# A change to a kernel

A Trainium2 kernel in raw Bass for eight cores. Each change is traced through the code before it is run; then its result is given, and at the end why.

## The inputs

From the reference program:

~~~python
D_MODEL = 1024
BATCH = 1
SEQ = 512
DEPTH = 1
CHUNK = 64
EPS = 1e-6
NEG_INF = -1e30
SSD_EXPAND = 2
D_SSD = SSD_EXPAND * D_MODEL
SSD_HEAD_DIM = 64
SSD_HEADS = D_SSD // SSD_HEAD_DIM
SSD_GROUPS = 4
SSD_STATE = 128
CONV_K = 4
CONV_DIM = D_SSD + 2 * SSD_GROUPS * SSD_STATE
ATTN_HEAD_DIM = 64
ATTN_HEADS = D_MODEL // ATTN_HEAD_DIM
ATTN_KV_HEADS = 4
ROPE_DIM = ATTN_HEAD_DIM // 4
ROPE_THETA = 500000.0
IDX_HEADS = 8
IDX_DIM = 64
DSA_MAX_TOPK = 256
QBLOCK = 128
IN_SIZES = (D_SSD, CONV_DIM, SSD_HEADS,
            ATTN_HEADS * ATTN_HEAD_DIM, ATTN_KV_HEADS * ATTN_HEAD_DIM, ATTN_KV_HEADS * ATTN_HEAD_DIM,
            IDX_HEADS * IDX_DIM, IDX_DIM, IDX_HEADS,
            D_MODEL, D_MODEL)
IN_DIM = sum(IN_SIZES)
PEER_HEADS = 8
PEER_TOPK = 16
N_KEYS = 128
N_EXPERTS = N_KEYS * N_KEYS
PEER_DKEY = 128
PEER_BLOCK = 128
kernel_name = "hybrid_ssd_dsa_peer_adaln_block"
~~~

The reference program's inputs, by name, type and shape, before any split over the cores:

~~~text
x: float32 [1, 512, 1024]
c: float32 [1, 1024]
positions: int32 [1, 512]
w_ada: float32 [1, 1024, 6144]
b_ada: float32 [1, 6144]
g_norm1: float32 [1, 1024]
g_norm2: float32 [1, 1024]
w_in: float32 [1, 1024, 9320]
conv_w: float32 [1, 4, 3072]
conv_b: float32 [1, 3072]
dt_bias: float32 [1, 32]
a_log: float32 [1, 32]
d_skip: float32 [1, 32]
g_ssd: float32 [1, 2048]
q_norm_g: float32 [1, 64]
k_norm_g: float32 [1, 64]
w_ssd_br: float32 [1, 2048, 1024]
w_attn_br: float32 [1, 1024, 1024]
w_out: float32 [1, 1024, 1024]
w_peer_q: float32 [1, 1024, 1024]
peer_subkeys: float32 [1, 8, 2, 128, 64]
peer_u: float32 [1, 16384, 1024]
peer_v: float32 [1, 16384, 1024]
~~~

## The kernel

This version passes the check below. Parts that the changes do not touch are left out, as marked.

~~~python
from contextlib import ExitStack
from itertools import islice
import numpy as np
import concourse.bass as bass
from concourse import mybir
P = 128
CORES = 8
T, D = 512, 1024
OWN = T // CORES
OWN0 = T - OWN
NT, NK = T // P, D // P
EPS = 1e-6
# ... lines 13 to 20 left out
HH = AH // 2
# ... lines 22 to 25 left out
PH, PK, NKEYS = 8, 16, 128
QH = PH // 2
# ... lines 28 to 30 left out
CW = 512
# ... lines 32 to 51 left out
def unit_names():
# ... lines 53 to 63 left out
    u += [("out", 4 * n + j) for n, j in OUT_UNITS] + [("pq", j) for j in range(8)]
# ... lines 65 to 80 left out
class Steps:
# ... lines 82 to 87 left out
    def wait(self, behind=0):
        if self.n > behind:
            self.eng.wait_ge(self.sem, self.n - behind)
def build(nc, A):
# ... lines 92 to 95 left out
    def at(name, shape, kb, dt=F):
        return nc.alloc_sbuf_tensor_at(name, shape, dt, offset=BASE + int(kb * KB))
# ... lines 98 to 106 left out
    ident, ones, tri, after = const("ident", [P, P]), const("ones", [P, P]), const("tri", [P, P]), const("after", [P, P])
    fold = const("fold", [P, P])
# ... lines 109 to 126 left out
    sm = const("sm", [P, 96])
# ... lines 128 to 133 left out
    xdec = at("xdec", [P, NT, CW], 85)
    btok = at("btok", [P, NT, SSD_G, SSD_N], 101)
    bT = at("bT", [P, SSD_G, T], 109)
    cacc, xsl = at("cacc", [P, 2, T], 93), at("xsl", [P, 2, T], 97)
    yT = at("yT", [P, NY, OWN], 125)
    rows1 = at("rows1", [P, 2, CW], 129)
    gt1, sh2 = rows1[:, 0], rows1[:, 1]
    whi = at("whi", [P, 2, UW], 117, R)
    wlo = [at("wlo0", [P, UW], 137, R), at("wlo1", [P, UW], 145, R)]
    ada = at("ada", [P, UW], 133)
    st = at("st", [P, CW], 141)
    mT = at("mT", [P, SSD_H, OWN], 149)
    kk = at("kk", [P, NT, KVH + 1, DH], 157)
    qq = at("qq", [P, HH + IH // 2, DH], 162)
    vt = at("vt", [P, NT, KVH * DH], 165)
    kT = at("kT", [P, 2, T], 169)
    kiT = at("kiT", [P, T], 175)
    qT = at("qT", [P, HH // 2, P], 173)
    qiT = at("qiT", [P, 2, P], 177)
    mb = at("mb", [P, T], 180)
    y = at("y", [P, D_SSD // 2], 182)
    z = at("z", [P, D_SSD // 2], 186)
    rr = at("rr", [P, SSD_H, OWN], 182)
    gs, ga = at("gs", [P, CW], 190), at("ga", [P, CW], 192)
    attn = at("attn", [P, HH * DH], 194)
    ctok = at("ctok", [P, CW], 192)
    cacC = at("cacC", [P, SSD_G, OWN], 190)
    adz = at("adz", [P, 2 * NT - 1, SSD_H], 143)
    cC = at("cC", [P, SSD_G, OWN], 206)
    cbm = at("cbm", [P, SSD_G, OWN], 192)
    hsq = at("hsq", [P, NT * KVH + HH, DH], 196)
    rot = at("rot", [P, 4, 32, ROT], 202)
    spl = at("spl", [P, 4, P], 141)
    rl = at("rl", [P, 4, T], 149)
    sco, work = at("sco", [P, T], 196), at("work", [P, T], 198)
    selm, eqm, cum = at("selm", [P, T], 200), at("eqm", [P, T], 202), at("cum", [P, T], 204)
    pm, pexp, pts = at("pm", [P, 2, T], 196), at("pexp", [P, 2, T], 200), at("pts", [P, 2, NT, P], 109)
    ytmp, ysq = at("ytmp", [P, CW], 204), at("ysq", [P, CW], 204)
    rows2 = at("rows2", [P, 4, CW], 157)
    sc2, gt2, g2, xh = (rows2[:, i] for i in range(4))
    attnT = at("attnT", [P, 4, P], 194)
    side = [at("side1", [P, UW], 175), side0, at("side2", [P, UW], 113)]
# ... lines 176 to 181 stand in the diff
    h2 = at("h2", [P, D], 186)
    cand, eqa = at("cand", [P, PK, PK], 190), at("eqa", [P, PK, PK], 191)
    v8, i8 = at("v8", [P, QH, 2, PK], 193), at("i8", [P, QH, 2, PK], 193.5, U32)
    if8 = at("if8", [P, QH, 2, PK], 197.5)
    sv, ci = at("sv", [P, QH, PK], 194.25), at("ci", [P, QH, PK], 194.5, U32)
    cab, cabf = at("cab", [P, 2, 8], 194.75, U32), at("cabf", [P, 2, 8], 195)
    sel, idxf = at("sel", [P, 2, 8], 195.25), at("idxf", [P, SLOTS], 195.5)
    idx = at("idx", [P, SLOTS], 196, U32)
    gsm = at("gsm", [P, QH, 4], 196.25)
    gex, dots, gel, coef = (at(n, [P, SLOTS], 196.5 + 0.25 * i) for i, n in enumerate(("gex", "dots", "gel", "coef")))
    place = at("place", [P, 8, OWN], 198)
    outh = at("outh", [P, CW], 200)
    row_kb = [4 * i for i in range(8)] + [85 + 4 * i for i in range(11)] + [32 + 4 * i for i in range(RING)]
    rows = [at(f"row{i}", [P, D], kb) for i, kb in enumerate(row_kb)]
    NB, OVER_RING = len(row_kb), len(row_kb) - RING
    ctx = ExitStack()
    with ctx:
        bank = [ctx.enter_context(nc.psum_tensor(f"bank{i}", [P, 512], F)) for i in range(8)]
        def sem(name):
            return ctx.enter_context(nc.semaphore(name))
        unit_in = [sem(f"unit_in{i}") for i in range(RING)]
        row_in = [sem(f"row_in{i}") for i in range(NB)]
        c_in, x_in, subk_in = sem("c_in"), [sem(f"x_in{i}") for i in range(NK // 2)], sem("subk_in")
        first_in, small_in = sem("first_in"), sem("small_in")
        unit_used, ada_used = sem("unit_used"), sem("ada_used")
        act_step, dve_step, pool_step = sem("act_step"), sem("dve_step"), sem("pool_step")
        consts_made, cond_done, mod_mm, mod_out = sem("consts_made"), sem("cond_done"), sem("mod_mm"), sem("mod_out")
        ada_out, x_scaled = sem("ada_out"), sem("x_scaled")
        kv_hi, kv_lo = sem("kv_hi"), sem("kv_lo")
        late_in, row_mm, row_out, row_added = sem("late_in"), sem("row_mm"), sem("row_out"), sem("row_added")
        row_scaled, h_hi = sem("row_scaled"), sem("h_hi")
        h_lo, w_hi, w_lo = sem("h_lo"), sem("w_hi"), sem("w_lo")
        sq_done, sq_pair, ssq_done, mean_done = sem("sq_done"), sem("sq_pair"), sem("ssq_done"), sem("mean_done")
        root_done, h_ready = sem("root_done"), sem("h_ready")
        kv_done, kv_out, small_done, small_out = sem("kv_done"), sem("kv_out"), sem("small_done"), sem("small_out")
        qi_done, qi_out, q_done, q_out = sem("qi_done"), sem("qi_out"), sem("q_done"), sem("q_out")
        rope_arg, rope_done, k_ready, q_ready = sem("rope_arg"), sem("rope_done"), sem("k_ready"), sem("q_ready")
        sp_dve, sp_act, ad_done = sem("sp_dve"), sem("sp_act"), sem("ad_done")
        c_done, c_first, c_conv, c_ready = sem("c_done"), sem("c_first"), sem("c_conv"), sem("c_ready")
        tile_done, tile_first, conv_done, silu_done = sem("tile_done"), sem("tile_first"), sem("conv_done"), sem("silu_done")
        suf_done, suf_exp, seg_done, seg_exp = sem("suf_done"), sem("suf_exp"), sem("seg_done"), sem("seg_exp")
        cb_done, m_done, w_done = sem("cb_done"), sem("m_done"), sem("w_done")
# ... lines 224 to 231 left out
        brs_done, bra_done, mg_done, quarters_done = sem("brs_done"), sem("bra_done"), sem("mg_done"), sem("quarters_done")
        quarters_out = sem("quarters_out")
        o_done, x1_done, x1_sq, ss2_done = sem("o_done"), sem("x1_done"), sem("x1_sq"), sem("ss2_done")
        h2_done, h2f_done, h2_out = sem("h2_done"), sem("h2f_done"), sem("h2_out")
        pq_done, pq_out, pqt_done, pqt_out = sem("pq_done"), sem("pq_out"), sem("pqt_done"), sem("pqt_out")
        sc_done, sc_out = sem("sc_done"), sem("sc_out")
        idx_ready, side_in, gexp_done, dot_done = sem("idx_ready"), sem("side_in"), sem("gexp_done"), sem("dot_done")
# ... lines 239 to 259 left out
        def lo_hi(t, h):
            return t[64 * h:64 * h + 64]
        @block.sync
        def _(sp):
# ... lines 264 to 294 left out
            for i in range(early, len(UNITS)):
# ... lines 296 to 307 left out
                if UNITS[i] == ("pq", 0):
                    sp.wait_ge(y_out, SSD_G)
                    sp.dma_start(subk[:], A["subkeys"].rearrange("p (h n) -> p h n", n=NKEYS)).then_inc(subk_in, 16)
# ... lines 311 to 315 left out
        def _(pool):
            step = Steps(pool, pool_step)
            for t, v in ((eps, EPS), (ident, 0.0), (ones, 1.0), (tri, 1.0), (after, 1.0), (fold, 0.0)):
                step(pool.memset(t[:], v))
            step(pool.iota(iota16[:], [[1, PK]], base=0, channel_multiplier=0, allow_small_or_imprecise_dtypes=True))
            step.wait()
# ... lines 322 to 327 left out
            for off in (0, 64, -64):
                step.wait()
                step(pool.affine_select(out=fold[:], in_=fold[:], compare_op=ALU.not_equal, fill=1.0, base=off,
                                        pattern=[[-1, P]], channel_multiplier=1))
            step.wait()
            pool.sem_inc(consts_made, 1)
# ... lines 334 to 353 left out
            for n, (table, s) in enumerate(GATHERS):
                if table == "U" and s % 8 == 0:
                    pool.wait_ge(idx_ready, s // 8 + 1)
                if n == OVER_RING:
                    pool.wait_ge(pq_done, QH)
# ... lines 359 to 368 left out
        def _(act):
# ... lines 370 to 377 left out
            step(act.activation(sm[:, 95:96], eps[:], ACT.Sqrt))
            act.wait_ge(ssq_done, 1)
            act.activation(rms[:, 0], bank[7][:], ACT.Sqrt, scale=1.0 / D, bias=eps[:]).then_inc(root_done, 1)
            def high_part(u):
# ... lines 382 to 389 left out
                act.activation(whi[:, m % 2], unit(u), ACT.Copy).then_inc(w_hi, 1)
            tile_unit = list(SPLIT)
            def kv_high(j):
# ... lines 393 to 395 left out
                act.activation(whi[:, j % 2], unit(("kv", j)), ACT.Copy).then_inc(kv_hi, 1)
            for n in range(NK // 2):
                act.wait_ge(ada_used, 4 * n + 4)
                act.activation(acc[:, n % 2], bank[5 + n % 2][:, 0:AC // 2], ACT.Copy).then_inc(ada_out, 1)
                if n == 0:
                    kv_high(0)
                else:
                    act.wait_ge(mod_out, n + 1)
                    for k in (2 * n, 2 * n + 1):
                        act.activation(xT[:, k], xT[:, k], ACT.Copy, scale=a1[:, k:k + 1]).then_inc(x_scaled, 1)
                for k in (2 * n, 2 * n + 1):
                    act.wait_ge(h_ready, k + 1)
                    act.activation(hTh[:, k], xT[:, k], ACT.Copy).then_inc(h_hi, 1)
                if n + 1 < NK // 2:
                    kv_high(n + 1)
            act.activation(h_last[:], xT[:, :, T - P:], ACT.Copy).then_inc(h_hi, 1)
            high_part(tile_unit[0])
            for t in range(NT):
                act.wait_ge(kv_done, NK // 2 + t)
                act.activation(kk[:, t, 0:KVH].rearrange("p h d -> p (h d)"), bank[t][:, 0:256], ACT.Copy).then_inc(kv_out, 1)
                act.activation(vt[:, t], bank[t][:, 256:512], ACT.Copy).then_inc(kv_out, 1)
# ... lines 417 to 421 left out
            act.activation(sm[:, 32:48], sm[:, 0:16], ACT.Sqrt).then_inc(root_done, 1)
            sm4 = bank[4][:, 0:NT * 96].rearrange("p (t c) -> p t c", t=NT)
            act.wait_ge(small_done, 1)
            act.activation(kk[:, :, KVH], sm4[:, :, SSD_H:96], ACT.Copy).then_inc(small_out, 1)
            act.activation(dt[:], sm4[:, :, 0:SSD_H], ACT.Copy).then_inc(small_out, 1)
            act.wait_ge(qi_done, 1)
            act.activation(qq[:, HH:].rearrange("p h d -> p (h d)"), bank[5][:, 0:256], ACT.Copy).then_inc(qi_out, 1)
            act.activation(wi[:], bank[5][:, 256:260], ACT.Copy, scale=float(IH ** -0.5)).then_inc(qi_out, 1)
# ... lines 430 to 450 left out
            def tp_evac(n):
                act.wait_ge(tp_done, n + 1)
                w = 256 if n == 4 else 512
                act.activation(tp_dst[n], bank[TP_BANK[n]][:, 0:w], ACT.Copy).then_inc(tp_out, 1)
# ... lines 455 to 459 left out
            act.activation(qq[:, 0:HH].rearrange("p h d -> p (h d)"), bank[6][:], ACT.Copy).then_inc(q_out, 1)
            act.wait_ge(mean_done, 2)
            act.activation(sm[:, 48:56], sm[:, 16:24], ACT.Sqrt).then_inc(root_done, 1)
            first_tap(1)
            act.wait_ge(c_done, 1)
            act.activation(ctok[:], bank[3][:], ACT.Copy).then_inc(c_first, 1)
# ... lines 466 to 485 left out
            for h in range(2):
                act.activation(lo_hi(eacs, h), lo_hi(bank[3], h)[:, 96 + 16 * h:112 + 16 * h], ACT.Exp).then_inc(suf_exp, 1)
            silu(3)
            def scaled_row(j):
                if j % NK:
                    wait_unit(act, ("row", j))
                    act.activation(unit(("row", j)), unit(("row", j)), ACT.Copy, scale=cT[:, j % NK:j % NK + 1]).then_inc(row_scaled, 1)
# ... lines 493 to 498 left out
            def state_copy(g):
# ... lines 500 to 502 left out
                act.activation(st[:], bank[5][:], ACT.Copy).then_inc(st_out, 1)
            def y_square(g):
# ... lines 505 to 508 left out
                act.activation(ysq[p0], y[p0, CW * (g % 2):CW * (g % 2) + CW], ACT.Square,
                               accum_out=sm[p0, 64 + g:65 + g]).then_inc(ysq_done, 1)
            def y_sqrt(g):
                p0 = slice(64 * (g // 2), 64 * (g // 2) + 64)
                act.wait_ge(ysq_done, g + 1)
                act.activation(sm[p0, 72 + g:73 + g], sm[p0, 64 + g:65 + g], ACT.Sqrt, scale=1.0 / CW, bias=eps[p0]).then_inc(root_done, 1)
            def y_transposed(g):
                act.wait_ge(yt_done, g + 1)
                act.activation(yT[:, 4 * g:4 * g + 4].rearrange("p j t -> p (j t)"), bank[6][:, 0:256], ACT.Copy).then_inc(yt_out, 1)
            def own_product(i):
                dst = (z[:, 0:CW], z[:, CW:], gs[:], ga[:])[i]
                act.wait_ge(own_done, i + 1)
                act.activation(dst, bank[3][:], ACT.Silu if i < 2 else ACT.Sigmoid).then_inc(own_out, 1)
            for t in range(NY):
                a = t - ATTN0
                if 0 <= a < HH:
                    act.wait_ge(negmax, a + 1)
                    if a >= 2:
                        act.wait_ge(pt_done, a - 1)
                    act.activation(pexp[:, a % 2], pm[:, a % 2], ACT.Exp, bias=sm[:, 16 + a:17 + a],
                                   accum_out=sm[:, 24 + a:25 + a]).then_inc(exp_done, 1)
                if a == HH + 1:
                    act.wait_ge(quarters_done, 1)
                    act.activation(attnT[:].rearrange("p j c -> p (j c)"), bank[4][:], ACT.Copy).then_inc(quarters_out, 1)
                if t and t % 4 == 0:
                    own_product(t // 4 - 1)
                if t >= 6 and t % 4 == 2:
                    y_square((t - 6) // 4)
                first_tap(4 + t)
                if t == 1:
                    for n in range(5, 9):
                        tp_evac(n)
                if 0 <= a < HH:
                    act.wait_ge(pt_done, a + 1)
                    if a >= 2:
                        act.wait_ge(pv_done, a - 1)
                    act.activation(pts[:, a % 2].rearrange("p t c -> p (t c)"), bank[4][:], ACT.Copy).then_inc(pt_out, 1)
                if t >= 5 and t % 4 == 1:
                    state_copy((t - 5) // 4)
                silu(4 + t)
                for j in range(2 * t + 2, min(2 * t + 4, 4 * NK)):
                    scaled_row(j)
                if t >= 6 and t % 4 == 2:
                    y_sqrt((t - 6) // 4)
                if t >= 7 and t % 4 == 3:
                    y_transposed((t - 7) // 4)
            own_product(3)
            state_copy(3)
            y_square(3)
            y_sqrt(3)
            y_transposed(3)
            for i in range(2):
# ... lines 561 to 581 stand in the diff
                if j == 1:
                    act.wait_ge(h2f_done, 1)
                    for h in range(2):
                        act.activation(h2[:, CW * h:CW * h + CW], bank[h][:], ACT.Copy).then_inc(h2_out, 1)
            def best_exp(j):
                act.wait_ge(idx_ready, 2 * j + 2)
                act.activation(gex[:, PK * j:PK * j + PK], sv[:, j], ACT.Exp, bias=gsm[:, j, 0:1],
                               accum_out=gsm[:, j, 1:2]).then_inc(gexp_done, 1)
            def gelu(j):
                act.wait_ge(dot_done, PK * j + PK)
                act.activation(gel[:, PK * j:PK * j + PK], dots[:, PK * j:PK * j + PK], ACT.Gelu).then_inc(gelu_done, 1)
            def places(j):
                act.wait_ge(coef_done, j + 1)
                for s in range(PK * j, PK * j + PK):
                    if s >= 8:
                        act.wait_ge(row_used, s - 7)
                    act.activation(place[:, s % 8], fold[:, 0:OWN], ACT.Copy, scale=coef[:, s:s + 1]).then_inc(placed, 1)
            best_exp(0)
            best_exp(1)
            for j in range(QH):
                gelu(j)
                if j + 2 < QH:
                    best_exp(j + 2)
                places(j)
        @block.vector
        def _(dve):
            step = Steps(dve, dve_step)
            def do(ins):
                step(ins)
                step.wait()
            def normalise(k):
                step(dve.tensor_tensor(xT[:, k], xT[:, k], rms[:, 1], ALU.mult))
            def kv_low(j):
                dve.wait_ge(kv_hi, j + 1)
                dve.tensor_tensor(wlo[j % 2][:], unit(("kv", j)), whi[:, j % 2].bitcast(F), ALU.subtract).then_inc(kv_lo, 1)
            def h_tiles(n):
                ks = slice(2 * n, 2 * n + 2)
                tp = bank[5 + n % 2][:, AC // 2:].rearrange("p (i f k c) -> p f k i c", i=2, f=2, k=2)[:, :, :, :, 0]
                dve.wait_ge(mod_mm, n + 1)
                do(dve.tensor_tensor(part[:], tp[:, 0], bada[:, ks], ALU.add))
                do(dve.tensor_tensor(mod[:, ks], tp[:, 1], part[:], ALU.add))
                do(dve.scalar_tensor_tensor(a1[:, ks], mod[:, ks, 1], 1.0, g1[:, ks], ALU.add, ALU.mult))
                dve.sem_inc(mod_out, 1)
                def shifted(k):
# ... lines 626 to 661 left out
            step.wait()
# ... lines 663 to 673 left out
            dve.sem_inc(rope_arg, 2)
            NKH = NT * KVH
            def head_norm(blocks, c0, n, gain):
# ... lines 677 to 679 left out
                step.wait()
                do(dve.tensor_reduce(sm[:, c0:c0 + n], hsq[:, c0:c0 + n], AX.X, ALU.add))
                do(dve.tensor_scalar(sm[:, c0:c0 + n], sm[:, c0:c0 + n], 1.0 / DH, EPS, ALU.mult, ALU.add))
                dve.sem_inc(mean_done, 1)
                dve.wait_ge(root_done, 2 if c0 == 0 else 3)
                do(dve.reciprocal(sm[:, c0:c0 + n], sm[:, 32 + c0:32 + c0 + n]))
                for x3, c in blocks:
                    m = x3.shape[1]
                    step(dve.tensor_tensor(x3, x3, sm[:, c:c + m].unsqueeze(2).to_broadcast([P, m, DH]), ALU.mult))
                step.wait()
                for x3, c in blocks:
                    step(dve.tensor_tensor(x3, x3, gain[:].unsqueeze(1).to_broadcast([P, x3.shape[1], DH]), ALU.mult))
                step.wait()
            def rope(blocks):
# ... lines 694 to 699 left out
                step.wait()
# ... lines 701 to 704 left out
                step.wait()
# ... lines 706 to 710 left out
            dve.sem_inc(k_ready, 1)
# ... lines 712 to 719 left out
            dve.sem_inc(sp_dve, 1)
# ... lines 721 to 731 left out
            dve.sem_inc(ad_done, 1)
# ... lines 733 to 744 left out
            def index_scores():
# ... lines 746 to 752 left out
                dve.sem_inc(ixs_done, 1)
            def index_mask():
                dve.wait_ge(fold_done, 1)
                do(dve.tensor_tensor(sco[:], bank[6][:], mask[:], ALU.mult))
                dve.sem_inc(ixm_done, 1)
# ... lines 758 to 761 left out
            def top_rounds(a, b):
                for r in range(a, b):
                    o = slice(8 * r, 8 * r + 8)
                    if r == 0:
                        for h in range(2):
                            c = slice(h * T // 2, h * T // 2 + T // 2)
                            step(dve.max(lo_hi(best, h)[:, o], lo_hi(sco, h)[:, c]))
                        step.wait()
                        for h in range(2):
                            c = slice(h * T // 2, h * T // 2 + T // 2)
                            step(dve.match_replace(lo_hi(keys, h), lo_hi(best, h)[:, o], lo_hi(sco, h)[:, c], -3e38))
                        step.wait()
# ... lines 774 to 777 left out
            def threshold():
                for h in range(2):
                    step(dve.tensor_copy(lo_hi(other, h), lo_hi(best, 1 - h)[:, ::-1]))
                step.wait()
                do(dve.tensor_tensor(other[:, 1:], best[:, 0:TOPK - 1], other[:, 1:], ALU.min))
                do(dve.tensor_reduce(sm[:, 7:8], work[:, T // 2 + TOPK - 1:], AX.X, ALU.max))
            def select():
                do(dve.tensor_scalar(selm[:], sco[:], sm[:, 7:8], 0.0, ALU.is_gt, ALU.add, accum_out=sm[:, 8:9]))
                do(dve.tensor_scalar(eqm[:], sco[:], sm[:, 7:8], None, ALU.is_equal))
                do(dve.tensor_tensor_scan(cum[:], eqm[:], eqm[:], 0.0, ALU.add, ALU.max))
                do(dve.tensor_scalar(sm[:, 9:10], sm[:, 8:9], -1.0, float(TOPK), ALU.mult, ALU.add))
            def select_rest():
                do(dve.scalar_tensor_tensor(cum[:], cum[:], sm[:, 9:10], eqm[:], ALU.is_le, ALU.mult))
# ... lines 791 to 802 left out
            dve.sem_inc(q_ready, 1)
# ... lines 804 to 824 left out
            step.wait()
            dve.sem_inc(w_done, 1)
# ... lines 827 to 834 left out
            def state_in(n):
# ... lines 836 to 849 left out
                step.wait()
                dve.sem_inc(xt_out, 1)
            def group(g):
                p0 = slice(64 * (g // 2), 64 * (g // 2) + 64)
                return p0, slice(CW * (g % 2), CW * (g % 2) + CW), [sm[p0, c + g:c + g + 1] for c in (64, 68, 72, 76)]
            def y_in(g):
# ... lines 856 to 862 left out
                dve.sem_inc(y_out, 1)
# ... lines 864 to 871 left out
            def attention_out():
                dve.wait_ge(exp_done, HH)
                do(dve.reciprocal(sm[:, 32:40], sm[:, 24:32]))
                dve.wait_ge(pv_done, HH)
                dve.tensor_tensor(attn[:].rearrange("p (e j d) -> p e j d", e=2, j=4), bank[7][:].rearrange("p (e j d) -> p e j d", e=2, j=4),
                                  sm[:, 32:40].rearrange("p (j e) -> p e j", e=2).unsqueeze(3).to_broadcast([P, 2, 4, DH]),
                                  ALU.mult).then_inc(attn_done, 1)
            for t in range(NY):
                a = t - ATTN0
                if 0 <= a < HH:
                    dve.wait_ge(s_done, a + 1)
                    if a >= 2:
                        dve.wait_ge(exp_done, a - 1)
                    do(dve.tensor_tensor_reduce(out=pm[:, a % 2], in0=bank[4][:], in1=mb[:], scale=DH ** -0.5, scalar=-3e38,
                                                op0=ALU.add, op1=ALU.max, accum_out=sm[:, 8 + a:9 + a]))
                    dve.tensor_scalar(sm[:, 16 + a:17 + a], sm[:, 8 + a:9 + a], -1.0, None, ALU.mult).then_inc(negmax, 1)
                if a == HH:
                    attention_out()
                if t >= 6 and t % 4 == 2:
                    y_in((t - 6) // 4)
                if t >= 7 and t % 4 == 3:
                    y_norm((t - 7) // 4)
                if t == 0:
                    own_pairs()
                if t - 1 in ROW_TILES:
                    dve.wait_ge(late_in, 16 * N_LATE)
                    n = ROW_TILES.index(t - 1)
                    mod_row((gt1, sh2, sc2)[n], 6, n + 1)
                conv(4 + t)
                if t:
                    state_in(t - 1)
                if t < 3:
                    top_rounds(*(FIRST_ROUNDS + (TOPK // 8 - FIRST_ROUNDS) * n // 3 for n in (t, t + 1)))
                if t == 3:
                    threshold()
                    select()
                if t == 4:
                    select_rest()
            state_in(15)
            y_in(3)
            y_norm(3)
            dve.wait_ge(own_out, 4)
            dve.wait_ge(bra_done, 1)
            do(dve.tensor_tensor(mgt[:], bank[0][:], ga[:], ALU.mult))
            for i, c in enumerate((slice(0, 256), slice(256, CW))):
                dve.wait_ge(brs_done, i + 1)
                do(dve.tensor_tensor(mg[:, c], bank[1 + i][:, 0:256], gs[:, c], ALU.mult))
                dve.tensor_tensor(mg[:, c], mg[:, c], mgt[:, c], ALU.add).then_inc(mg_done, 1)
            mod_row(gt2, 7, 4)
            dve.wait_ge(row_out, 3)
            do(dve.scalar_tensor_tensor(sc2[:], sc2[:], 1.0, g2[:], ALU.add, ALU.mult))
            for i in range(2):
                c = slice(256 * i, 256 * i + 256)
                dve.wait_ge(*((o_done, 1) if i else (unit_used, PE_ORDER["out", 3] + 1)))
# ... lines 926 to 942 stand in the diff
                c = cand[:].rearrange("p a b -> p (a b)")[:, 0:n * n]
                do(dve.tensor_tensor(c.rearrange("p (a b) -> p a b", a=n), v8[:, j, 0, 0:n].unsqueeze(2).to_broadcast([P, n, n]),
                                     v8[:, j, 1, 0:n].unsqueeze(1).to_broadcast([P, n, n]), ALU.add))
                return c
            def pick(j, b, row, n, bits):
                o = slice(8 * b, 8 * b + 8)
                do(dve.max(sv[:, j, o], row))
                do(dve.max_index(ci[:, j, o], sv[:, j, o], row))
                step(dve.tensor_scalar(cab[:, 0], ci[:, j, o], bits, None, ALU.logical_shift_right))
                do(dve.tensor_scalar(cab[:, 1], ci[:, j, o], n - 1, None, ALU.bitwise_and))
                do(dve.tensor_copy(cabf[:], cab[:]))
                q = eqa[:].rearrange("p a b -> p (a b)")[:, 0:PK * n]
                q3 = q.rearrange("p (a b) -> p a b", a=PK)
                q4 = q.rearrange("p (e k j) -> p e k j", e=2, k=8)
                do(dve.tensor_tensor(q3, cabf[:].rearrange("p e k -> p (e k)").unsqueeze(2).to_broadcast([P, PK, n]),
                                     iota16[:, 0:n].unsqueeze(1).to_broadcast([P, PK, n]), ALU.is_equal))
                do(dve.tensor_tensor(q4, q4, if8[:, j, :, 0:n].unsqueeze(2).to_broadcast([P, 2, 8, n]), ALU.mult))
                do(dve.tensor_reduce(sel[:].rearrange("p e k -> p (e k)"), q3, AX.X, ALU.add))
                c = slice(PK * j + 8 * b, PK * j + 8 * b + 8)
# ... lines 962 to 971 stand in the diff
                step.wait()
                best_of(j, 1)
                row = sums(j, PK)
                do(dve.match_replace(row, sv[:, j, 0:8], row, -3e38))
                pick(j, 1, row, PK, 4)
            def choose(j):
                choose_first(j)
                choose_rest(j)
            def products(j):
                if j == 0:
                    dve.wait_ge(h2_out, 2)
                for s in range(PK * j, PK * j + PK):
                    n = GATHER_AT["U", s]
                    dve.wait_ge(row_in[n % NB], 16 * (n // NB + 1))
                    r = rows[n % NB][:]
                    dve.tensor_tensor_reduce(out=r, in0=r, in1=h2[:], scale=1.0, scalar=0.0, op0=ALU.mult, op1=ALU.add,
                                             accum_out=dots[:, s:s + 1]).then_inc(dot_done, 1)
            def weights(j):
                c = slice(PK * j, PK * j + PK)
                dve.wait_ge(gexp_done, j + 1)
                do(dve.reciprocal(gsm[:, j, 2:3], gsm[:, j, 1:2]))
                dve.wait_ge(gelu_done, j + 1)
                dve.scalar_tensor_tensor(coef[:, c], gel[:, c], gsm[:, j, 2:3], gex[:, c], ALU.mult, ALU.mult).then_inc(coef_done, 1)
            choose(0)
            choose(1)
            products(0)
            choose(2)
            weights(0)
            products(1)
            choose(3)
            weights(1)
            products(2)
            weights(2)
            products(3)
            weights(3)
            dve.wait_ge(row_used, SLOTS)
            do(dve.tensor_tensor(outh[:], bank[2][:], gt2[:], ALU.mult))
            dve.tensor_tensor(outh[:], outh[:], x1[:], ALU.add).then_inc(out_made, 1)
        @block.tensor
        def _(pe):
            pe.wait_ge(consts_made, 1)
            for k in range(0, NK, 2):
# ... lines 1014 to 1016 left out
            def mod_row(r, b):
                pe.wait_ge(row_added, NK * (r + 1))
                for h in range(2):
                    ins = pe.matmul(lo_hi(bank[b], h), ones[:, 0:64], ada[:, CW * h:CW * h + CW], start=True, stop=True)
# ... lines 1021 to 1023 left out
            def pair(name, j, units, lhs, b, width=CW):
# ... lines 1025 to 1027 left out
                for a in range(n):
                    k = n * (j % units) + a
                    for h in range(2):
                        ins = pe.matmul(lo_hi(b, h)[:, 0:width], lhs(k), w[:, a, h], start=(k == 0), stop=(k == n * units - 1))
# ... lines 1032 to 1094 left out
            for h in range(2):
                for k in range(NK):
                    ins = pe.matmul(lo_hi(bank[5], h)[:, 256:260], own(k), w_small[:, k, 96 + 4 * h:100 + 4 * h],
# ... lines 1098 to 1110 left out
            def prep_t(n):
                o = bank[TP_BANK[n]]
                if n == 2:
                    for t in range(NT):
                        for e in range(2):
                            ins = pe.matmul(lo_hi(o, e)[:, t * P:(t + 1) * P], kk[:, t, KVH], ident[:], start=True, stop=True)
                elif n < 5:
                    for i in range((4, 4, 0, 4, 2)[n]):
                        src = kk[:, i, 2 * n:2 * n + 2] if n < 2 else qq[:, 2 * i:2 * i + 2] if n == 3 else qq[:, HH + 2 * i:HH + 2 * i + 2]
                        ins = pe.transpose(o[:, i * P:(i + 1) * P], src.rearrange("p h d -> p (h d)"), ident[:])
# ... lines 1121 to 1153 left out
            for n in range(4):
                e = slice(64 * (n % 2), 64 * (n % 2) + 64)
                for h in range(2):
                    ins = pe.matmul(lo_hi(bank[2 + n], h), qiT[e, n // 2, 64 * h:64 * h + 64], kiT[e], start=True, stop=True)
# ... lines 1158 to 1162 left out
            pe.matmul(bank[6][:], fold[:], sco[:], start=True, stop=True).then_inc(fold_done, 1)
# ... lines 1164 to 1167 left out
            for h in range(2):
                ins = pe.matmul(lo_hi(bank[3], h)[:, 0:P], tri[64:128, 64:128], ad[64:128].rearrange("p t h -> p (t h)"),
# ... lines 1170 to 1195 left out
            def y_mm(g):
# ... lines 1197 to 1201 left out
                o5, o6 = lo_hi(bank[5], g // 2), lo_hi(bank[6], g // 2)
# ... lines 1203 to 1207 left out
            def y_t(g):
                p0 = slice(64 * (g // 2), 64 * (g // 2) + 64)
                pe.wait_ge(yn_done, g + 1)
                for f in range(4):
                    c = CW * (g % 2) + P * f
                    ins = pe.transpose(bank[6][:, OWN * f:OWN * f + OWN], y[p0, c:c + P], ident[p0, p0])
                ins.then_inc(yt_done, 1)
            def scores(n):
# ... lines 1216 to 1220 left out
                for h in range(2):
                    ins = pe.matmul(lo_hi(bank[4], h), qT[e, n // 2, 64 * h:64 * h + 64], kT[e, h], start=True, stop=True)
# ... lines 1223 to 1228 left out
            def values(n):
                pe.wait_ge(pt_out, n + 1)
                e, j = n % 2, n // 2
                for h in range(2):
                    o = lo_hi(bank[7], h)[:, (4 * e + j) * DH:(4 * e + j + 1) * DH]
# ... lines 1234 to 1238 left out
            def quarters(o, src, js=range(4)):
                for j in js:
                    ins = pe.transpose(o[:, j * P:(j + 1) * P], src[:, j * P:(j + 1) * P], ident[:])
                ins.then_inc(quarters_done, 1)
            def by_quarter(x):
                return lambda k: x[:, k % 4, 64 * (k // 4):64 * (k // 4) + 64]
            for t in range(NY):
# ... lines 1246 to 1277 left out
                if 0 <= a < HH:
                    values(a)
                if t >= 5 and t % 4 == 1:
                    y_mm(g)
                if a == HH:
                    pe.wait_ge(attn_done, 1)
                    quarters(bank[4], attn)
            pe.wait_ge(quarters_out, 1)
            pe.wait_ge(conv_done, 19)
            for j in range(4):
                pair("br_a", j, 8, by_quarter(attnT), bank[0])
            x_t(15)
            for j in range(4, 8):
                pair("br_a", j, 8, by_quarter(attnT), bank[0])
            state(3)
            def br_s(j, parts):
                wait_unit(pe, ("br_s", j))
                w = unit(("br_s", j)).rearrange("p (h c) -> p h c", h=2)
                for i in parts:
                    for h in range(2):
                        ins = pe.matmul(lo_hi(bank[1 + i], h)[:, 0:256], yT[:, j], w[:, h, 256 * i:256 * i + 256], start=(j == 0), stop=(j == 15))
                if 1 in parts:
                    free("br_s", j, ins)
                return ins
            pe.wait_ge(yt_out, 3)
            pe.wait_ge(conv_done, 20)
            for j in range(3):
                br_s(j, (0, 1))
            y_mm(3)
            for j in range(3, 10):
                br_s(j, (0, 1))
            y_t(3)
            for j in range(10, 12):
                br_s(j, (0, 1))
            pe.wait_ge(yt_out, 4)
            for j in range(12, 16):
                ins = br_s(j, (0,))
            ins.then_inc(brs_done, 1)
            for j in range(12, 16):
                br_s(j, (1,))
            pe.wait_ge(own_out, 4)
            pe.wait_ge(mg_done, 1)
            quarters(bank[5], mg, (0, 1))
# ... lines 1321 to 1340 stand in the diff
                pe.wait_ge(pq_out, j + 1)
                pe.transpose(bank[4 + j % 2][:, 0:P], pq[:, j * P:(j + 1) * P], ident[:]).then_inc(pqt_done, 1)
            def key_scores(j):
# ... lines 1344 to 1349 stand in the diff
                        ins = pe.matmul(lo_hi(bank[6 + e], h)[:, 0:NKEYS], pqT[k, j, 64 * h:64 * h + 64], subk[k, QH * h + j],
# ... lines 1351 to 1368 stand in the diff
                        p0 = slice(64 * h, 64 * h + 64)
                        ins = pe.matmul(bank[h][:], fold[p0], h2h[p0], start=True, stop=True)
# ... lines 1371 to 1377 stand in the diff
                pe.wait_ge(row_in[n % NB], 16 * (n // NB + 1))
                for h in range(2):
                    ins = pe.matmul(lo_hi(bank[2], h), place[:, s % 8], rows[n % NB][:, CW * h:CW * h + CW],
                                    start=(s == 0), stop=(s == SLOTS - 1))
                ins.then_inc(row_used, 1)
def lay_out(inp):
    a = {k: np.asarray(v) for k, v in inp.items()}
    col = lambda v: np.ascontiguousarray(v.reshape(-1, P).T)
    w_in = a["w_in"][0]
    def block(w):
        return [w[256 * j:256 * j + 256].reshape(2, P, CW).transpose(1, 0, 2).reshape(P, UW) for j in range(NK // 2)]
    def tiles(w):
        return [w[:, P * j:P * j + P].reshape(NK, P, P).transpose(1, 0, 2).reshape(P, UW) for j in range(4)]
    def pair(lo, hi):
        width = lo.shape[1]
        n = UW // (2 * width)
        w = np.stack([lo, hi], axis=1)
        return [w[n * P * j:n * P * (j + 1)].reshape(n, P, 2, width).transpose(1, 0, 2, 3).reshape(P, UW)
                for j in range(w.shape[0] // (n * P))]
    def halves(w):
        n = w.shape[1] // 2
        return pair(w[:, :n], w[:, n:])
    order = [4 * e + j for j in range(4) for e in range(2)]
    wq = w_in[:, C_Q:C_Q + AH * DH].reshape(D, 2, HH, DH)[:, :, order].reshape(D, AH * DH)
    cols = lambda c, n=CW: w_in[:, c:c + n]
    parts = {"kv": block(cols(C_K)), "qi": halves(cols(C_QI)), "q": halves(wq), "c": block(cols(C_C)), "b": tiles(cols(C_B)),
             "gs": halves(cols(C_G, D)), "ga": halves(cols(C_G + D, D)), "br_s": halves(a["w_ssd_br"][0]),
             "br_a": halves(a["w_attn_br"][0]), "out": [u for i in range(2) for u in pair(*(a["w_out"][0][:, c + 256 * i:c + 256 * i + 256] for c in (0, CW)))]}
    heads = a["w_peer_q"][0].reshape(2, 2, 2, P, 2, QH, P).transpose(5, 1, 3, 0, 2, 4, 6)
    parts["pq"] = [heads[j, i].reshape(P, UW) for j in range(QH) for i in range(2)]
    for b in range(SSD_G):
        parts[f"xs{b}"] = tiles(cols(C_XS + CW * b))
    for i in range(2):
        parts[f"z{i}"] = pair(cols(C_Z + CW * i), cols(C_Z + D + CW * i))
    w_ada = a["w_ada"][0]
    first = w_ada[:, :THIRD].reshape(4, 2, P, 2, NK // 2, 2, P).transpose(4, 0, 2, 1, 5, 3, 6)
    parts["ada0"] = [first[n, i].reshape(P, UW) for n in range(NK // 2) for i in range(4)]
    parts["row"] = [w_ada[P * k:P * k + P, THIRD + UW * i:THIRD + UW * i + UW] for i in range(4) for k in range(NK)]
    small = np.concatenate([cols(C_DT, SSD_H), cols(C_KI, DH), cols(C_WI, IH)], axis=1)
    by_half = lambda v: np.repeat(v.reshape(2, -1), OWN, axis=0)
    b_rows = a["b_ada"][0, THIRD:].reshape(4, D)
    wide = lambda v: np.broadcast_to(v.reshape(1, -1), (P, v.size))
    packed = {
# ... lines 1421 to 1423 left out
    shared = {
# ... lines 1425 to 1427 left out
        "subkeys": a["peer_subkeys"][0].transpose(1, 3, 0, 2).reshape(P, PH * NKEYS),
# ... lines 1429 to 1433 left out
    for c in range(CORES):
# ... lines 1435 to 1437 left out
        at = np.zeros(T, pos.dtype)
# ... lines 1439 to 1442 left out
        half = x[n - OWN:n].reshape(OWN, 2, CW).transpose(1, 0, 2).reshape(P, CW)
# ... lines 1444 to 1448 left out
def kernel(**inputs):
# ... lines 1450 to 1454 left out
    aps["out"] = nc.dram_tensor("out", (P, CW), mybir.dt.float32, kind="ExternalOutput").ap()
    build(nc, aps)
    r = run_bass_kernel_spmd(nc, maps, core_ids=list(range(CORES)))
    outs = [r.results[c]["out"].reshape(2, OWN, CW).transpose(1, 0, 2).reshape(OWN, D) for c in range(CORES)]
    return np.ascontiguousarray(np.concatenate(outs))[None]
~~~

## The check

Each version is built for the chip and then run in the instruction-level simulator with its race detector on. The run must end, and the outputs must be finite and agree with the reference within bounds. A version can fail by a data race, a semaphore race, a deadlock, NaN or inf, wrong values, a read of memory that it has not written, or a refusal by the build. The simulator fills memory that was never written with NaN and refuses most reads of bytes that still belong to an earlier tile.

## Change 1, to the kernel above

~~~diff
--- before.py
+++ after.py
@@ -176,6 +176,7 @@
     mg, mgt, mgT = at("mg", [P, CW], 173), at("mgt", [P, CW], 175), at("mgT", [P, 4, P], 178)
     x1, h2h, h2T = at("x1", [P, CW], 165), at("h2h", [P, CW], 167), at("h2T", [P, 4, P], 169)
     x1sq = at("x1sq", [P, CW], 171)
+    gh, gT, sh2T = at("gh", [P, CW], 180), at("gT", [P, 4, P], 190), at("sh2T", [P, 4, P], 192)
     subk = at("subk", [P, PH, NKEYS], 149)
     pq, pqT = at("pq", [P, CW], 171), at("pqT", [P, QH, P], 173)
     sc = at("sc", [P, QH, 2, NKEYS], 182)
@@ -561,21 +562,28 @@
                 act.wait_ge(quarters_done, 2 + i)
                 act.activation(mgT[:, 2 * i:2 * i + 2].rearrange("p j c -> p (j c)"), bank[(5, 3)[i]][:, 256 * i:256 * i + 256],
                                ACT.Copy).then_inc(quarters_out, 1)
+            act.wait_ge(quarters_done, 4)
+            act.activation(sh2T[:].rearrange("p j c -> p (j c)"), bank[1][:], ACT.Copy).then_inc(quarters_out, 1)
             for i in range(2):
                 act.wait_ge(x1_done, i + 1)
                 act.activation(x1sq[:, 256 * i:256 * i + 256], x1[:, 256 * i:256 * i + 256], ACT.Square,
                                accum_out=sm[:, 80 + i:81 + i]).then_inc(x1_sq, 1)
+                act.wait_ge(quarters_done, 5 + i)
+                act.activation(gT[:, 2 * i:2 * i + 2].rearrange("p j c -> p (j c)"), bank[(5, 7)[i]][:, 256 * i:256 * i + 256],
+                               ACT.Copy).then_inc(quarters_out, 1)
             act.wait_ge(ss2_done, 1)
             act.activation(sm[:, 82:83], bank[3][:, 0:1], ACT.Sqrt, scale=1.0 / D, bias=eps[:]).then_inc(root_done, 1)
-            for i in range(2):
-                act.wait_ge(quarters_done, 4 + i)
-                act.activation(h2T[:, 2 * i:2 * i + 2].rearrange("p j c -> p (j c)"), bank[(5, 7)[i]][:, 256 * i:256 * i + 256],
-                               ACT.Copy).then_inc(quarters_out, 1)
             for j in range(QH):
-                act.wait_ge(pq_done, j + 1)
-                act.activation(pq[:, j * P:(j + 1) * P], bank[j][:, 0:P], ACT.Copy).then_inc(pq_out, 1)
+                if j:
+                    act.wait_ge(pq_done, j + 1)
+                    act.activation(pq[:, j * P:(j + 1) * P], bank[j][:, 0:P], ACT.Copy).then_inc(pq_out, 1)
                 act.wait_ge(pqt_done, j + 1)
                 act.activation(pqT[:, j], bank[4 + j % 2][:, 0:P], ACT.Copy).then_inc(pqt_out, 1)
+                if j == 0:
+                    for i in range(2):
+                        act.wait_ge(quarters_done, 7 + i)
+                        act.activation(h2T[:, 2 * i:2 * i + 2].rearrange("p j c -> p (j c)"), bank[(1, 3)[i]][:, 256 * i:256 * i + 256],
+                                       ACT.Copy).then_inc(quarters_out, 1)
                 act.wait_ge(sc_done, j + 1)
                 act.activation(sc[:, j, 0], bank[6][:, 0:NKEYS], ACT.Copy).then_inc(sc_out, 1)
                 act.activation(sc[:, j, 1], bank[7][:, 0:NKEYS], ACT.Copy).then_inc(sc_out, 1)
@@ -926,17 +934,22 @@
                 do(dve.tensor_tensor(x1[:, c], bank[(6, 4)[i]][:, 0:256], gt1[:, c], ALU.mult))
                 do(dve.tensor_tensor(x1[:, c], x1[:, c], xh[:, c], ALU.add))
                 dve.sem_inc(x1_done, 1)
-            do(dve.tensor_tensor(h2h[:], x1[:], sc2[:], ALU.mult))
+                do(dve.tensor_tensor(gh[:, c], x1[:, c], sc2[:, c], ALU.mult))
+                dve.sem_inc(h2_done, 1)
             dve.wait_ge(root_done, 8)
             do(dve.reciprocal(sm[:, 83:84], sm[:, 82:83]))
             for c in (slice(0, 256), slice(256, CW)):
-                dve.scalar_tensor_tensor(h2h[:, c], h2h[:, c], sm[:, 83:84], sh2[:, c], ALU.mult, ALU.add).then_inc(h2_done, 1)
+                dve.scalar_tensor_tensor(h2h[:, c], gh[:, c], sm[:, 83:84], sh2[:, c], ALU.mult, ALU.add).then_inc(h2_done, 1)
+            dve.wait_ge(pq_done, 1)
+            do(dve.tensor_copy(pq[:, 0:P], bank[2][:, 0:P]))
+            dve.scalar_tensor_tensor(pq[:, 0:P], bank[0][:, 0:P], sm[:, 83:84], pq[:, 0:P], ALU.mult, ALU.add).then_inc(pq_out, 1)
             def best_of(j, b):
+                src = [bank[6 + e][:, 0:NKEYS] for e in range(2)] if j == b == 0 else [sc[:, j, e] for e in range(2)]
                 for e in range(2):
-                    step(dve.max(v8[:, j, e, 8 * b:8 * b + 8], sc[:, j, e]))
+                    step(dve.max(v8[:, j, e, 8 * b:8 * b + 8], src[e]))
                 step.wait()
                 for e in range(2):
-                    step(dve.max_index(i8[:, j, e, 8 * b:8 * b + 8], v8[:, j, e, 8 * b:8 * b + 8], sc[:, j, e]))
+                    step(dve.max_index(i8[:, j, e, 8 * b:8 * b + 8], v8[:, j, e, 8 * b:8 * b + 8], src[e]))
                 step.wait()
                 step(dve.tensor_copy(if8[:, j, :, 8 * b:8 * b + 8], i8[:, j, :, 8 * b:8 * b + 8]))
             def sums(j, n):
@@ -962,10 +975,15 @@
                 do(dve.scalar_tensor_tensor(idxf[:, c], sel[:, 0], float(NKEYS), sel[:, 1], ALU.mult, ALU.add))
                 dve.tensor_copy(idx[:, c], idxf[:, c]).then_inc(idx_ready, 1)
             def choose_first(j):
-                dve.wait_ge(sc_out, 2 * j + 2)
+                if j:
+                    dve.wait_ge(sc_out, 2 * j + 2)
+                else:
+                    dve.wait_ge(sc_done, 1)
                 best_of(j, 0)
                 pick(j, 0, sums(j, 8), 8, 3)
             def choose_rest(j):
+                if j == 0:
+                    dve.wait_ge(sc_out, 2)
                 for e in range(2):
                     step(dve.match_replace(sc[:, j, e], v8[:, j, e, 0:8], sc[:, j, e], -3e38))
                 step(dve.tensor_scalar(gsm[:, j, 0:1], sv[:, j, 0:1], -1.0, None, ALU.mult))
@@ -1321,20 +1339,22 @@
             mod_row(3, 7)
             pe.wait_ge(mg_done, 2)
             quarters(bank[3], mg, (2, 3))
+            quarters(bank[1], sh2)
             for n, j in OUT_UNITS:
                 if n == 0:
                     pe.wait_ge(quarters_out, 2 if j == 0 else 3)
                 pair("out", 4 * n + j, 4, by_quarter(mgT), bank[(6, 4)[n]], 256)
-            pe.wait_ge(x1_sq, 2)
-            pe.matmul(bank[3][:, 0:1], fold[:], sm[:, 80:81], start=True, stop=False)
-            pe.matmul(bank[3][:, 0:1], fold[:], sm[:, 81:82], start=False, stop=True).then_inc(ss2_done, 1)
-            def query(j, i):
+            def query(j, i, src, o):
                 wait_unit(pe, ("pq", 2 * j + i))
                 w = unit(("pq", 2 * j + i)).rearrange("p (k h c) -> p k h c", k=4, h=2)
                 for a in range(4):
                     k = 4 * (a // 2) + 2 * i + a % 2
                     for h in range(2):
-                        ins = pe.matmul(lo_hi(bank[j], h)[:, 0:P], by_quarter(h2T)(k), w[:, a, h], start=(k == 0), stop=(k == NK - 1))
+                        ins = pe.matmul(lo_hi(o, h)[:, 0:P], by_quarter(src)(k), w[:, a, h], start=(k == 0), stop=(k == NK - 1))
+                return ins
+            def head_query(j, i):
+                pe.wait_ge(quarters_out, 7 + i)
+                ins = query(j, i, h2T, bank[j])
                 if i:
                     ins.then_inc(pq_done, 1)
             def query_t(j):
@@ -1344,6 +1364,8 @@
                 pe.wait_ge(pqt_out, j + 1)
                 if j:
                     pe.wait_ge(sc_out, 2 * j)
+                if j == 1:
+                    pe.wait_ge(idx_ready, 1)
                 for e in range(2):
                     k = slice(64 * e, 64 * e + 64)
                     for h in range(2):
@@ -1351,18 +1373,30 @@
                                         start=True, stop=True)
                 ins.then_inc(sc_done, 1)
             pe.wait_ge(row_out, 4)
+            pe.wait_ge(h2_done, 1)
+            quarters(bank[5], gh, (0, 1))
+            pe.wait_ge(quarters_out, 4)
             for i in range(2):
-                pe.wait_ge(h2_done, i + 1)
-                quarters(bank[(5, 7)[i]], h2h, (2 * i, 2 * i + 1))
+                query(0, i, sh2T, bank[2])
+            pe.wait_ge(h2_done, 2)
+            quarters(bank[7], gh, (2, 3))
+            pe.wait_ge(x1_sq, 2)
+            pe.matmul(bank[3][:, 0:1], fold[:], sm[:, 80:81], start=True, stop=False)
+            pe.matmul(bank[3][:, 0:1], fold[:], sm[:, 81:82], start=False, stop=True).then_inc(ss2_done, 1)
+            for i in range(2):
+                pe.wait_ge(quarters_out, 5 + i)
+                ins = query(0, i, gT, bank[0])
+            ins.then_inc(pq_done, 1)
+            pe.wait_ge(subk_in, 16)
             pe.wait_ge(root_done, 8)
-            pe.wait_ge(subk_in, 16)
-            for i in range(2):
-                pe.wait_ge(quarters_out, 4 + i)
-                query(0, i)
             for j in range(QH):
                 query_t(j)
+                if j == 0:
+                    for i in range(2):
+                        pe.wait_ge(h2_done, 3 + i)
+                        quarters(bank[(1, 3)[i]], h2h, (2 * i, 2 * i + 1))
                 if 0 < j < QH - 1:
-                    query(j + 1, 0)
+                    head_query(j + 1, 0)
                 key_scores(j)
                 if j == 1:
                     for h in range(2):
@@ -1371,7 +1405,7 @@
                     ins.then_inc(h2f_done, 1)
                 if j < QH - 1:
                     for i in range(j > 0, 2):
-                        query(j + 1, i)
+                        head_query(j + 1, i)
             for s in range(SLOTS):
                 n = GATHER_AT["V", s]
                 pe.wait_ge(placed, s + 1)
~~~

### Trace

1. The diff in order.
 - Allocations: `gh` at 180, `gT` at 190 and `sh2T` at 192, 2 KiB each.
 - ACT: one `sh2T` evacuation (bank 1), two `gT` evacuations (banks 5 and 7), `h2T` moved into j = 0 (banks 1 and 3), and the head-0 `pq` copy dropped.
 - DVE: `gh` made by halves, `h2_done` raised four times, `pq` for head 0 built from banks 2 and 0, and `best_of(0, 0)` reading banks 6 and 7.
 - DVE waits: `choose_first(0)` waits on `sc_done`, and `choose_rest(0)` on `sc_out`.
 - PE: `quarters(bank[1], sh2)`, a `query` with source and bank, `head_query`, an `idx_ready` wait in `key_scores(1)`, and a reordered tail.

2. Do the new buffers overwrite live bytes?
 - `gh` takes 180 to 182, the old `mb`. DVE read `mb` for the attention maxima, long before on its own queue and under later step waits. `mgT` ends at 180 and `sc` starts at 182.
 - `gT` takes 190 to 192, over `gs`. The last read of `gs` is DVE's `mg` product. ACT writes `gT` after `quarters_done` 5, behind `h2_done` 1.
 - `sh2T` takes 192 to 194, over `ga`, last read for `mgt`. ACT writes it after `quarters_done` 4, behind `mg_done` 2.
 - `cand` (190), `eqa` (191) and `v8`/`i8` (193) are written after `sc_done` 1, behind PE's last read of `gT` and `sh2T`.
 The space question closes.

3. Count `quarters_done`: `attn` 1, `mg` 2 and 3, `sh2` 4, `gh` 5 and 6, `h2h` 7 and 8. ACT waits 2+i, 4, 5+i, 7+i, and its `quarters_out` values match. PE waits 4 before `sh2T`, 5+i before `gT`, and 7+i in `head_query`. Every number agrees.

4. Count `h2_done`: two `sem_inc` calls after `do(...)` give 1 and 2. The two `scalar_tensor_tensor` instructions give 3 and 4. PE waits 1, 2, then 3+i. All increments come from DVE, in order.

5. Is `sh2` ready when PE transposes it? DVE writes it through `mod_row` inside the `t` loop, and `mg_done` 2 comes later on that queue. The end of `mod_row` and PE's reuse of bank 6 between rows are left out, so the exact completion edge cannot be printed. The shown lines expose no missing edge.

6. Banks during the tail.
 - Bank 1: `br_s` output read before `mg_done` 1, `sh2` read by `quarters_out` 4, `h2h` read by `quarters_out` 7. `head_query(1, 0)` waits for 7.
 - Bank 2: read for `mg` before `mg_done` 2, then the shift query. DVE reads that before `pq_out` 1, which `query_t(0)` awaits ahead of `head_query(2, 0)`.
 - Bank 3: `mg` quarters read by `quarters_out` 3, the sum of squares by `root_done` 8, `h2h` by `quarters_out` 8. PE passed each before rewriting.
 - Bank 5: `mg` read by `quarters_out` 2, `gh` by 5. `query_t(1)` is later.
 - Bank 7: `row_out` 4 precedes the `gh` transposes, and `quarters_out` 6 precedes `key_scores(0)`.
 - Banks 4 and 6: `x1` reads end before `h2_done` 2.
 - Banks 0 and 1 for `h2f_done`: bank 0 is covered by `pq_out` 1, bank 1 by `pq_out` 2 at `query_t(1)`.

7. Is the algebra kept? `h2h = gh * r + sh2`, with r in `sm[:, 83:84]`. `fold` makes r equal on partitions t and t+64, the two partitions of one token. The query is linear, so bank 0 times r plus bank 2 is right. For i = 0, k is 0, 1, 4, 5, so only quarters 0 and 1 are read. For i = 1, k is 2, 3, 6, 7. `start` falls on k = 0 and `stop` on k = 7, in both banks.

8. Are the DVE operands legal? The copy reads bank 2 alone. The `scalar_tensor_tensor` has bank 0 as its one PSUM tensor, `pq` being SBUF, and the `do` orders the copy first. `max` reads one PSUM input, and `max_index` takes `v8` from SBUF and data from PSUM. `pq` shares 171 with `x1sq`, but PE waits `x1_sq` 2 before `pq_done` 1, so DVE writes afterwards.

9. Can the queues lock? ACT's `gT` half 0 needs `h2_done` 1 and `row_out` 4, both supplied without ACT's later work. PE's `pq_done` 1 precedes `query_t(0)`, which needs DVE's `pq_out` 1. DVE needs `root_done` 8, given after `ss2_done`. PE's `h2h` transposes need `h2_done` 3 and 4, issued before DVE's `pq` work. `key_scores(0)` needs `pqt_out` 1, which ACT gives before waiting for quarters 7. `key_scores(1)` needs `idx_ready` 1 from `choose_first(0)`, which needs only `sc_done` 1. `pq_done` still reaches QH = 4, so the ring gathers release. No cycle appears.

10. Who reads banks 6 and 7 after `key_scores(0)`? ACT: `act.wait_ge(sc_done, j + 1)` with j = 0, then `sc[:, j, 0]` from bank 6 and `sc[:, j, 1]` from bank 7. DVE: `dve.wait_ge(sc_done, 1)`, then `dve.max(..., src[e])` on bank 6 and bank 7, then `max_index` on both. Is there an edge between them? The old `dve.wait_ge(sc_out, 2 * j + 2)` supplied it, and the diff removes it for j = 0. `choose_rest(0)` waits `sc_out` 2 only after all PSUM reads. PE's `idx_ready` 1 and `sc_out` 2 waits protect the next write, not reader from reader.

11. Does reader against reader matter? PSUM — Partial Sum Buffer, in the Trainium skill, counts a ScalarE read with a VectorE read of one bank and quadrant as a collision, and says that colliding readers mostly get wrong data. Both engines here take all 128 partitions and columns 0 to 127. One increment, `sc_done` 1, releases both, starting on bank 6. By then DVE has finished `pq`, and ACT has only the two `h2T` copies ahead of its wait, so overlap is likely. Head 1 onwards keeps its `sc_out` wait.

12. Weighing. Space, counts, algebra, operand rules and queue order all close. The unordered pair on banks 6 and 7 stays open, and is a PSUM bank conflict by the chip's rule. Since both accesses are reads, a detector looking only for a write in the pair would let it through, leaving real uncertainty. The forecast is a bank conflict between ACT's `sc` copy and DVE's `max` for head 0.

Verdict before the run: it fails with a data race (chance of passing: 42 in 100).

### Result

The version failed with a data race.

~~~text
PsumBankConflict: PSUM bank conflict (core 0): Activation READ(bank6) and the earlier DVE READ(bank6) both use PSUM bank 6, partitions 0-31, and nothing orders them: the earlier instruction is DVE instruction #424 and engine Activation is only synchronized with DVE instructions through #423.
Prior Instruction I-2660 : DVE Max wait:S[sc_done]>=1 out=[dt.float32@v8_150_set:[[128, 128], [1, 8]]] in=[dt.float32@bank6_set:[[512, 128], [1, 128]]]  update:S[dve_step]++1
Current Instruction I-1673 : ACT Activation wait:S[sc_done]>=1 out=[dt.float32@sc_146_set:[[1024, 128], [1, 128]]] in=[dt.float32@bank6_set:[[512, 128], [1, 128]], 0, 1, 0] func=ActivationFunctionType.Copy  update:S[sc_out]++1
~~~

## Trying a fix

Steps 10 and 11 found this. Prior I-2660 is `dve.max` of `best_of(0, 0)`, DVE #424; current I-1673 is ACT's `sc` copy, ordered only through #423. Both wait `sc_done` 1. ACT should wait for `idx_ready` 1, keeping DVE's direct reads and covering both banks.

~~~diff
--- before.py
+++ after.py
@@ -586,4 +586,6 @@
                                        ACT.Copy).then_inc(quarters_out, 1)
                 act.wait_ge(sc_done, j + 1)
+                if j == 0:
+                    act.wait_ge(idx_ready, 1)
                 act.activation(sc[:, j, 0], bank[6][:, 0:NKEYS], ACT.Copy).then_inc(sc_out, 1)
                 act.activation(sc[:, j, 1], bank[7][:, 0:NKEYS], ACT.Copy).then_inc(sc_out, 1)
~~~

`idx_ready` 1 follows every DVE read of banks 6 and 7, including both `max_index` instructions, so both ACT copies are ordered. `choose_first(0)` needs no `sc_out`; only `choose_rest(0)` does, so no cycle forms. No count or space changes. The remaining risk is a fault hidden behind this one: another bank pair, a left-out line, or rounding in the split query changing a selected key. Chance of passing: 87 in 100.

The patched version passed the check.

The run confirms that ordering ACT's head-0 copies behind `idx_ready` 1 removes the conflict and that no further fault shows; the patched version was not run on a chip. The patch cures the fault but orders more than needed: the PSUM reads end with `best_of(0, 0)`, while `idx_ready` rises with the last instruction of `pick`. ACT's copies can no longer overlap `sums` and `pick` for head 0. DVE's direct PSUM reads stay. PE's own `idx_ready` wait is now redundant, since `sc_out` 2 follows it.

## Why change 1 failed

Two engines that use one PSUM bank and quadrant must be ordered, reads against reads included. The message applies this rule, and the Trainium skill's PSUM page states it. By that page, if the two overlap on a chip, the run completes with error status 1004 and the readers mostly get wrong data. The chip case was not run. Before the change, `dve.wait_ge(sc_out, 2 * j + 2)` put ACT's copies first, and DVE read `sc` in SBUF.

The trace in hindsight. The forecast before the run was right. Step 10 decided it, and step 11 supplied the rule for two readers; both hold. The result settles the doubt in step 12 whether the detector reports a pair of reads; it does. Step 5 rested on left-out lines of `mod_row`, as it said. Step 11's "overlap is likely" was an estimate of timing; the message needs only that nothing orders the pair.

To carry over. When a consumer is moved from an SBUF copy to the PSUM bank itself, check for an edge between it and the engine that still makes the copy, because on trn2 two readers on different engines in one bank and quadrant also collide when they overlap in time.
